# A change to a kernel

A Trainium2 kernel in raw Bass. Each change is traced through the code before it is run; then its result is given, and at the end why.

## The inputs

From the reference program:

~~~python
D_MODEL = 2048
BATCH = 1
SEQ = 256
DEPTH = 1
HEAD_DIM = 128
SB_HEADS = 8
DSA_HEADS = 8
IDX_HEADS = 16
IDX_DIM = 64
TOPK_MAX = 256
D_FF = 5632
CONV_WIDTH = 3
Q_BLOCK = 128
ROPE_THETA = 10000.0
NORM_EPS = 1e-6
N_MOD = 6
SB_WIDTH = SB_HEADS * HEAD_DIM
DSA_WIDTH = DSA_HEADS * HEAD_DIM
IDX_Q_WIDTH = IDX_HEADS * IDX_DIM
IN_SPLIT_SIZES = (SB_WIDTH, SB_WIDTH, SB_WIDTH, DSA_WIDTH, DSA_WIDTH, DSA_WIDTH,
                  IDX_Q_WIDTH, IDX_DIM, IDX_HEADS, D_MODEL, D_MODEL)
IN_WIDTH = 3 * SB_WIDTH + 3 * DSA_WIDTH + IDX_Q_WIDTH + IDX_DIM + IDX_HEADS + 2 * D_MODEL
N_META = 16
CONV_W = D_MODEL // 2
N_CONV_GROUPS = 16
CONV_K = 3
RWKV_W = D_MODEL // 2
HEAD_N = 64
N_RWKV_HEADS = RWKV_W // HEAD_N
DECAY_LORA = 96
AAA_LORA = 96
GATE_LORA = 256
FFN_K = 3
RMS_EPS = 1e-6
GN_EPS = 64e-5
DECAY_SCALE = math.exp(-0.5)
CONV_COLS = 3 * CONV_W
RWKV_COLS = 3 * RWKV_W + DECAY_LORA + AAA_LORA + GATE_LORA
IN_COLS = CONV_COLS + RWKV_COLS
def setup_inputs(seed=0):
    out = dict(first_inputs(seed))
    for name, value in second_inputs(seed + 1).items():
        if name != "x":
            out[name + "_2"] = value
    return out
def setup_inputs(seed=0):
    import zlib
    import numpy as np
    out = dict(_drawn_inputs(seed))
    spreads = {}
    factors = {'conv_b': 4.674,
     'w_decay_up_2': 8.0,
     'a_up_2': 3.4,
     'k_k_2': 8.0,
     'ln_x_w_2': 2.995,
     'ln_x_b_2': 7.735}
    for name, (base, spread) in spreads.items():
        noise = np.random.default_rng([zlib.crc32(name.encode()), seed]).standard_normal(out[name].shape)
        drawn = base * np.exp(spread * noise) if base else spread * noise
        out[name] = jnp.asarray(drawn.astype(out[name].dtype))
    for name, factor in factors.items():
        out[name] = (out[name] * factor).astype(out[name].dtype)
    return out
~~~

## The kernel

This version passes the check below. Parts that the changes do not touch are left out, as marked.

~~~python
import math
from contextlib import ExitStack
import numpy as np
import concourse.bass as bass
from concourse import mybir
F32 = mybir.dt.float32
F32R = mybir.dt.float32r
I32 = mybir.dt.int32
ACT = mybir.ActivationFunctionType
ALU = mybir.AluOpType
AX = mybir.AxisListType.X
P = 128
# ... lines 13 to 72 left out
STREAM = [("ada", 1, 28, 4, 1), ("sb", 4, 6, 3, 1), ("ki", 1, 2, 2, 3), ("qi", 1, 8, 4, 1), ("dsa", 4, 6, 3, 1),
# ... lines 74 to 92 left out
    count, before = [0] * NSLOT, {}
    for name, iters, units, slots, dmas in STREAM:
        before[name] = list(count)
# ... lines 96 to 99 left out
    count, before = 0, {}
# ... lines 101 to 107 left out
def first(i):
    return isinstance(i, int) and i == 0
# ... lines 110 to 147 left out
def build(nc, A, out):
    before, unit0 = landed_before(), units_before()
    with ExitStack() as ctx:
        cursor = [SBUF_START]
        def sb(name, shape, dt=F32, at=None):
# ... lines 153 to 159 left out
        bank = ctx.enter_context(nc.psum_tensor("bank", [P, 8, 512], F32))
# ... lines 161 to 235 left out
        hi_done, lo_done, used = sem("hi_done"), sem("lo_done"), sem("used")
# ... lines 237 to 250 left out
        z_done, s_done, o_done, zm_done, sp_done, l_done, d_done, w_done = (
            sem(n) for n in ("z_done", "s_done", "o_done", "zm_done", "sp_done", "l_done", "d_done", "w_done"))
        q_read, k_read, v_read, q2_read, k2_read, v2_read = (
            sem(n) for n in ("q_read", "k_read", "v_read", "q2_read", "k2_read", "v2_read"))
# ... lines 255 to 257 left out
        logits_done, max_done, exp_done, probs_done, turned, turned_read, o2_done = (
            sem(n) for n in ("logits_done", "max_done", "exp_done", "probs_done", "turned", "turned_read", "o2_done"))
# ... lines 260 to 288 left out
        def multiplied(eng, phase, u, i):
            eng.wait_ge(used, twice(phase, u, i) + 2)
# ... lines 291 to 294 left out
        def round_half(phase, u, i, h, n=SLOT):
# ... lines 296 to 299 left out
            nc.scalar.activation(half_of(whi, u, h, n), ring[:, u % PLAN[phase][3], h * n // 2:(h + 1) * n // 2], ACT.Copy)\
# ... lines 301 to 316 left out
        def all_read(eng, phase):
            multiplied(eng, phase, PLAN[phase][2] - 1, PLAN[phase][1] - 1)
# ... lines 319 to 332 left out
        def round_x(phase, u, i, srcs):
# ... lines 334 to 338 left out
            for src in srcs:
                n = src.shape[-1]
                last = nc.scalar.activation(xhi[:, u % 2, at:at + n], src, ACT.Copy)
# ... lines 342 to 366 left out
        (yaT, ybT, lowT, qT, kT, vS, s_a, s_b, s_c, s_d, s_e, s_f, small, biasM, tabs128, tabs64) = carve(
# ... lines 368 to 449 left out
        def _(sp):
# ... lines 451 to 509 left out
            phase("dsa", halves_of("dsa", A["w_in"], lambda s: DSA_OFF + s * W, UNIT))
# ... lines 511 to 576 left out
        def hand_act(n, shift=None, before_last=None):
            m = handed["act"]
            handed["act"] += 1
            for k in range(KD):
# ... lines 581 to 583 left out
                if shift is None:
                    ins = nc.scalar.activation(hhi[:, k, 0:n], hT[:, k, 0:n], ACT.Copy)
# ... lines 586 to 599 left out
        def _(pe):
# ... lines 601 to 638 left out
            def attend_values(e, probs):
                o = bank[:, 3, e * T:(e + 1) * T]
                nc.tensor.matmul(o, vS[:, 0, e * HD:(e + 1) * HD], probs[:, e, 0:T], start=True, stop=False)
                return nc.tensor.matmul(o[:, P:T], vS[:, 1, e * HD:(e + 1) * HD], probs[:, e, T:384], start=False, stop=True)
            def sb_scores(i):
                pe.wait_ge(q_read, i)
                pe.wait_ge(k_read, i)
                for e in range(2):
                    z = bank[:, 4 + e, :]
                    nc.tensor.matmul(z[:, 0:T], kT[:, e, 0:P], qT[:, e, :], start=True, stop=True)
                    nc.tensor.matmul(z[:, T:384], kT[:, e, P:T], qT[:, e, P:T], start=True, stop=True)\
                        .then_inc(z_done, 1)
# ... lines 651 to 658 left out
            def sb_values(i):
                pe.wait_ge(v_read, i)
                for e in range(2):
                    pe.wait_ge(w_done, i * 2 + (e - 1))
                    attend_values(e, s_f).then_inc(o_done, 1)
            def sb(i):
                if not first(i):
                    pe.wait_ge(q_read, i)
# ... lines 667 to 670 left out
                if not first(i):
                    sb_sums(i)
                    pe.wait_ge(v_read, i)
# ... lines 674 to 702 left out
            qi_free = [(k_read, 4), (v_read, 4), (evac["ki"], 2), (evac["qi"], 2)]
# ... lines 704 to 725 left out
            def dsa_scores(i):
                pe.wait_ge(q2_read, i)
                pe.wait_ge(k2_read, i)
                for e in range(2):
                    z = bank[:, 4 + e, :]
                    nc.tensor.matmul(z[:, 0:P], qT[:, e, 0:P], kT[:, e, 0:P], start=True, stop=True)
                    nc.tensor.matmul(z[:, P:384], qT[:, e, P:T], kT[:, e, :], start=True, stop=True)\
# ... lines 733 to 740 left out
            def dsa_values(i):
                pe.wait_ge(v2_read, i)
                for e in range(2):
                    pe.wait_ge(turned_read, i * 2 + (e - 1))
                    attend_values(e, s_f).then_inc(o2_done, 1)
            def dsa(i):
                if not first(i):
                    pe.wait_ge(q2_read, i)
                    project("dsa", 0, i, False, 0)
                    dsa_scores(i)
                    project("dsa", 1, i, False, 1)
                    dsa_turns(i)
                    pe.wait_ge(v2_read, i)
                    project("dsa", 2, i, True, 2)
# ... lines 755 to 760 left out
                project("dsa", 0, i, False, 0, between=dots_between)
                project("dsa", 1, i, False, 1)
                project("dsa", 2, i, True, 2)
                pe.wait_ge(relu_done, IDX_HEADS)
            repeat(pe, 4, dsa)
# ... lines 766 to 1201 left out
            for j in range(KW):
                pe.wait_ge(y_squared, j + 1)
                last = nc.tensor.matmul(bank[0:RH, 2, 0:NMIX], pick_heads(j), kk[:, j, MIX_AT:NT], start=j == 0, stop=j == KW - 1)
            last.then_inc(kk_summed, 1)
            pe.wait_ge(kk_inverse, 2)
            for j in range(KW):
                for e in range(2):
                    last = nc.tensor.matmul(bank[e * RN:(e + 1) * RN, j, 0:NMIX],
                                            const("ident")[0:RH, 2 * j + e:2 * j + e + 1].to_broadcast([RH, RN]), y_heads,
                                            start=True, stop=True)
                last.then_inc(kk_spread, 1)
            phase_end(pe, 17, meet=False)
            def mix(i):
                for u in range(8):
                    pe.wait_ge(x_lo, x_number("mix2", u, i) + 1)
                    w = parts(u, 2, W)
                    for k in range(2):
                        is_split(pe, "mix2", u, k, i)
                        for m in range(KW):
                            if u == 0 and k == 0:
                                if first(i):
                                    pe.wait_ge(kk_scaled, KW + m + 1)
                                else:
                                    pe.wait_ge(evac["mix2"], i * KW + (m + 1 - KW))
                            last = threefold(bank[:, m, 0:NMIX], [x[:, k, m * P:(m + 1) * P] for x in w],
                                             [x[:, u % 2, k * NMIX:(k + 1) * NMIX] for x in (xhi, xlo)], u == 0 and k == 0,
                                             u == 7 and k == 1)
                        last.then_inc(used, 1)
            repeat(pe, 2, mix)
            phase_end(pe, 18, meet=False)
            norm_pe(pe, NMIX, free=(evac["mix2"], KW + 2), added=True)
            keep_warm(1, 12)
            phase_end(pe, 19, meet=False)
            phase_end(pe, 20, meet=False)
            handed_on[0] += 1
            linear("up2", lambda s: (hx[:, :, :, META - HALO:NT], T + HALO, False) if s % 2 == 0 else
                   (hx[:, :, :, META:NT], T, True), sums=2)
            phase_end(pe, 21)
            by_rows("down2")
            phase_end(pe, 22, meet=False)
            norm_pe(pe, T, free=(tile_done, TOLD["down2"] + 2), free_squares=2)
            phase_end(pe, 23)
        @block.scalar
        def _(act):
            step = Steps(act, act_step)
            act.wait_ge(c_landed, 16)
            nc.scalar.activation(c_all, c_all, ACT.Silu).then_inc(c_ready, 1)
            act.wait_ge(ones_set, 1)
            act.wait_ge(x_loaded, 16)
            load_root_table()
            square_tiles(T, range(KD), lambda k: x1[:, k, :])
            norm_root(act, T)
            act.wait_ge(c_ready, 1)
            for n in range(2):
                nc.scalar.activation(c_chunk[n], c_all[:, n * LATE:(n + 1) * LATE], ACT.Copy).then_inc(c_ready, 1)
            act.wait_ge(params_in, 16)
            hand_act(T, mod[:, 0, :], lambda: round_unit("sb", 0, 0))
            round_unit("sb", 1, 0)
            phase_end(act, 1, meet=False)
            phase_end(act, 2, meet=False)
            def sine(n):
                act.wait_ge(angle_done, n + 1)
                dst = (tabs128[:, n % 2, 0:T], tabs64[:, n % 2, :])[n // 2]
                nc.scalar.activation(dst, turns[:, n, :], ACT.Sin).then_inc(sines, 1)
            def attended(i, o_sem, yT):
                act.wait_ge(o_sem, i * 2)
                nc.scalar.activation(tile(yT, i * 2 - 2), bank[:, 3, 0:T], ACT.Copy)
                nc.scalar.activation(tile(yT, i * 2 - 1), bank[:, 3, T:2 * T], ACT.Copy).then_inc(o_read, 1)
            def sb_softplus(i):
                for e in range(2):
                    act.wait_ge(zm_done, i * 2 + (e - 1))
                    step(nc.scalar.activation(s_b[:, e, :], s_a[:, e, :], ACT.Abs))
                    step(nc.scalar.activation(s_c[:, e, :], s_b[:, e, :], ACT.Exp, scale=-1.0))
                    nc.scalar.activation(s_d[:, e, :], s_c[:, e, :], ACT.Ln, bias=ones[:, 0:1]).then_inc(l_done, 1)
            def sb_weights(i):
                for e in range(2):
                    act.wait_ge(d_done, i * 2 + (e - 1))
                    nc.scalar.activation(s_f[:, e, :], s_b[:, e, :], ACT.Exp).then_inc(w_done, 1)
            def sb(i, last):
                if not first(i):
# ... lines 1282 to 1287 stand in the diff
                    sine(0)
# ... lines 1289 to 1297 stand in the diff
                else:
                    sine(2)
                    sine(3)
            rotated(act, 4, sb)
            step.leave(3)
            sb_softplus(4)
            ahead(round_unit, "ki", 0, True)
            sb_weights(4)
            for u in range(2, 8):
                round_unit("qi", u, 0)
                if u == 3:
                    attended(4, o_done, yaT)
            def head_relus(h0, h1):
                for h in range(h0, h1):
                    act.wait_ge(dots_done, h + 1)
                    if h >= 2:
                        act.wait_ge(relu_used, h - 1)
                    nc.scalar.activation(relu[:, (h % 2) * 384:(h % 2 + 1) * 384], bank[:, dots_bank(h), 0:384], ACT.Relu,
                                         scale=IDX_D ** -0.5 * IDX_HEADS ** -0.5).then_inc(relu_done, 1)
            def dsa_exps(i):
                for e in range(2):
                    act.wait_ge(max_done, i * 2 + (e - 1))
                    nc.scalar.activation(s_b[:, e, 0:P], s_a[:, e, 0:P], ACT.Exp, bias=small[:, 8 * e:8 * e + 1],
                                         accum_out=small[:, 8 * e + 2:8 * e + 3])
                    nc.scalar.activation(s_b[:, e, P:384], s_a[:, e, P:384], ACT.Exp, bias=small[:, 8 * e + 1:8 * e + 2],
                                         accum_out=small[:, 8 * e + 3:8 * e + 4]).then_inc(exp_done, 1)
            def dsa_turned(i):
                for e in range(2):
                    act.wait_ge(turned, i * 2 + (e - 1))
                    nc.scalar.activation(s_f[:, e, :], bank[:, 6 + e, 0:384], ACT.Copy).then_inc(turned_read, 1)
            round_unit("dsa", 0, 0)
            head_relus(0, 8)
            round_unit("dsa", 1, 0)
            head_relus(8, 12)
            def dsa(i, last):
                round_unit("dsa", 2, i)
                if first(i):
                    head_relus(12, 16)
                round_unit("dsa", 3, i)
                if not first(i):
                    dsa_exps(i)
                round_unit("dsa", 4, i)
                round_unit("dsa", 5, i)
                if not first(i):
# ... lines 1342 to 1347 stand in the diff
            rotated(act, 4, dsa)
            def merge(i, last):
                if first(i):
                    act.wait_ge(y_lo, 1)
                    act.dma_start(c_merge, A["c_rows"][:, 2 * LATE:D]).then_inc(c_landed, 16)
                    dsa_exps(4)
                    act.wait_ge(c_landed, 32)
                    nc.scalar.activation(c_merge, c_merge, ACT.Silu).then_inc(c_ready, 1)
                else:
                    act.wait_ge(merged, i * 2)
                for s in range(2):
                    for u in (2, 3) if s == 0 else (4, 5):
                        round_unit("merge", u, i)
                    if first(i) and s == 0:
                        dsa_turned(4)
                    multiplied(act, "merge", 2 * s + 1, i)
                    for t in range(2):
                        nc.scalar.activation(gates[:, 2 * s + t, :], bank[:, (GATE_A, GATE_B)[s], t * T:(t + 1) * T], ACT.Sigmoid)\
                            .then_inc(merge_read[2 + s], 1)
                if first(i):
                    attended(4, o2_done, ybT)
                    act.wait_ge(o_read, 8)
                    nc.scalar.activation(ybs[:, :, 0, :], ybT, ACT.Copy).then_inc(y_hi, 1)
                ahead(round_unit, "merge", i, last)
            rotated(act, 8, merge)
            phase_end(act, 6, stands_for=4)
            def by_rows_act(phase, src):
                _, count, per, _, _ = PLAN[phase]
                def body(i, last):
                    if first(i):
                        for u in range(2):
                            round_x(phase, u, i, src(u, i))
                    for u in range(2, per):
                        round_x(phase, u, i, src(u, i))
                        round_unit(phase, u, i)
                    for u in range(2):
                        if not last:
                            round_x(phase, u, i + 1, src(u, i + 1))
                            round_unit(phase, u, i + 1)
                    if last and phase in AFTER:
                        round_unit(AFTER[phase], 0, 0)
                        round_half(AFTER[phase], 1, 0, 0)
                rotated(act, count, body)
            by_rows_act("wo", lambda u, i: [tile(mergedT, i * 4 + u)])
            load_root_table()
            square_tiles(T, range(KD), lambda k: x1[:, k, :], lambda k: act.wait_ge(tile_done, TOLD["wo"] + k + 1))
            norm_root(act, T)
            round_half("up", 1, 0, 1)
            phase_end(act, 7, meet=False)
            hand_act(T, mod[:, 3, :])
            phase_end(act, 8)
            def linear_act(phase, read, roots=None):
                _, count, per, _, _ = PLAN[phase]
                def body(i, last):
                    crossed = phase in CROSSED and first(i)
                    if crossed:
                        for u in range(2, 5):
                            round_unit(phase, u, i)
                        if roots:
                            token_roots(roots)
                        round_unit(phase, 5, i)
                        read(0, i)
                        read(1, i)
                    for s in range(2 if crossed else 0, per // 2):
                        if s < per // 2 - 1:
                            round_unit(phase, 2 * s + 2, i)
                            round_unit(phase, 2 * s + 3, i)
                        else:
                            ahead(round_unit, phase, i, last)
                        read(s, i)
                rotated(act, count, body)
            def up(s, i):
                if s == 0 and not first(i):
                    act.wait_ge(acted, i * 4)
                multiplied(act, "up", last_unit("up", s, i), i)
                for t in range(2):
                    q = 2 * s + t
                    nc.scalar.activation(cv[:, q, 0:T], bank[:, q, T:2 * T], ACT.Copy).then_inc(rest_copied, 1)
                for t in range(2):
                    q = 2 * s + t
# ... lines 1428 to 1439 left out
            nc.scalar.activation(hhi[:, :, 0:META], hT[:, :, 0:META], ACT.Copy).then_inc(h_meta, 1)
            by_rows_act("down", lambda u, i: [tile(actT, i * 4 + u)])
            phase_end(act, 10, meet=False)
            def hand_raw(ready, src, dst, g, then=None):
                for f in range(KD):
                    act.wait_ge(tile_done, ready + f + 1)
                    nc.scalar.activation(dst(hhi, f), src(f), ACT.Copy, scale=g[:, f:f + 1]).then_inc(h_hi, 1)
# ... lines 1447 to 1466 left out
            def rkv(s, i):
                for t in range(2):
# ... lines 1469 to 1472 left out
                    nc.scalar.activation(tile(zr, f), zt[:, t, :], ACT.Copy, scale=m).then_inc(own_done, 1)
# ... lines 1474 to 1478 left out
            def lora(s, i):
                for t, (dst, src, m) in enumerate(lora_parts[2 * s:2 * s + 2]):
                    act.wait_ge(z_ready, 3 * KW + 2 * s + t + 1)
                    nc.scalar.activation(dst, src, ACT.Copy, scale=m).then_inc(own_done, 1)
# ... lines 1483 to 1512 left out
            def exps_first():
                act.wait_ge(zeroed, 3)
                nc.scalar.activation(vM[:, :, 0:META], tiles[:, V_AT:V_AT + KW, 0:META], ACT.Copy).then_inc(exps_done, 1)
# ... lines 1516 to 1522 left out
            def copy_w1(g, l):
                n = level_at(g, l)
                act.wait_ge(w1_done, n + 1)
                nc.scalar.activation(W1.rearrange("p a t -> p (a t)"), bank[:, 0, :], ACT.Copy).then_inc(w1_ready, 1)
            def copy_tokens(g, k):
                act.wait_ge(tok_done, 4 * g + k + 1)
                b = (5, 6, 7, 5)[k] if g == 0 else 3 + k % 2
                if k == 3:
                    ins = nc.scalar.activation(XA[:, :, C:P], bank[:, b, :].rearrange("p (j t) -> p j t", j=8), ACT.Copy)
                else:
                    ins = nc.scalar.activation((tB, tK, tV)[k], bank[:, b, :], ACT.Copy)
                ins.then_inc(tok_ready, 1)
            def copy_xl(g):
                act.wait_ge(xl_done, g + 1)
                nc.scalar.activation(XA[:, :, 0:C], bank[:, 3, :].rearrange("p (j t) -> p j t", j=8), ACT.Copy).then_inc(xl_ready, 1)
            def copy_um(g):
                if g == 0:
                    act.wait_ge(um_done, 2)
                    nc.scalar.activation(UM[:, :, 0:C], bank[:, 4, :].rearrange("p (j t) -> p j t", j=8), ACT.Copy).then_inc(um_ready, 2)
                    return
                for half in range(2):
                    act.wait_ge(um_done, 2 * g + half + 1)
                    nc.scalar.activation(UM[:, 4 * half:4 * half + 4, :], bank[:, 4 + half, :].rearrange("p (j t) -> p j t", j=4),
                                         ACT.Copy).then_inc(um_ready, 1)
            def copy_y(g):
                act.wait_ge(y_done, g + 1)
                if g == 0:
                    nc.scalar.activation(yM[:, :, 0:META], bank[:, 6, :].rearrange("p (j t) -> p j t", j=8)[:, :, 0:META], ACT.Copy)\
                        .then_inc(y_read, 1)
                    return
                for s in range(2):
                    ins = nc.scalar.activation(by_slot(tiles[:, pairs_of(R_AT, g), META:NT], s),
                                               bank[:, 6 + s, 0:T].rearrange("p (a b t) -> p a b t", a=2, b=2), ACT.Copy)
# ... lines 1556 to 1565 left out
            for g in range(1, NG):
# ... lines 1567 to 1579 left out
                if not more:
                    act.wait_ge(bonus_ready, NG - 1)
                    nc.scalar.activation(tiles[:, R_AT:R_AT + KW, 0:META], yM[:, :, 0:META], ACT.Copy)
# ... lines 1583 to 1586 left out
            def copy_gates(js):
                for j in js:
                    act.wait_ge(gate_tiles, j + 1)
                    nc.scalar.activation(y_gate[:, j, :], bank[:, j % 3, 0:NMIX], ACT.Copy).then_inc(gate_copied, 1)
# ... lines 1591 to 1640 left out
            def up2(s, i):
                if s == 0 and not first(i):
                    act.wait_ge(evac["up2"], i * 8)
                if s % 2 == 0:
                    for t in range(2):
                        act.wait_ge(gate_scaled, i * 4 + (s + t + 1))
                        nc.scalar.activation(cv[:, 2 * s + t, 0:T], cv[:, 2 * s + t + 2, HALO:T + HALO], ACT.Copy,
                                             scale=pcol("conv_ffn", 4 * i + (s + t + 2 * KF))).then_inc(tap2_done, 1)
                else:
                    multiplied(act, "up2", last_unit("up2", s, i), i)
                    for t in range(2):
                        nc.scalar.activation(us[:, 2 * s + t, :], bank[:, 2 * s + t, T:2 * T], ACT.Copy).then_inc(rest2_copied, 1)
# ... lines 1653 to 1665 left out
        def _(dve):
# ... lines 1667 to 1681 left out
                step(nc.vector.tensor_scalar(angles[:, 0, :], posf, const("invf")[:, f:f + 1], None, ALU.mult))
                step(nc.vector.tensor_scalar(angles[:, 1, :], angles[:, 0, :], 1 / (2 * math.pi), 0.25 if cosine else 0.0,
                                             ALU.mult, ALU.add))
                step(nc.vector.tensor_scalar(angles[:, 1, :], angles[:, 1, :], ROUND, -ROUND, ALU.add, ALU.add))
                for c in (C1, C2, C3):
                    step(nc.vector.scalar_tensor_tensor(angles[:, 0, :], angles[:, 1, :], -c, angles[:, 0, :], ALU.mult, ALU.add))
                step(nc.vector.tensor_scalar(angles[:, 0, :], angles[:, 0, :], math.pi / 2 if cosine else 0.0, EDGE,
                                             ALU.add, ALU.min))
                nc.vector.tensor_scalar(turns[:, n, :], angles[:, 0, :], -EDGE, None, ALU.max).then_inc(angle_done, 1)
            flat = mod[:].rearrange("p a k -> p (a k)")
            dve.wait_ge(c_ready, 1)
            for u in range(2 * KD):
                if u < ADA_FIRST:
                    dve.wait_ge(early_landed[u], 16)
                    row = ada_first[:, u, :]
                else:
                    arrived(dve, "ada", u - ADA_FIRST, 0)
                    row = ring[:, (u - ADA_FIRST) % NSLOT, :]
                nc.vector.scalar_tensor_tensor(row, row, 1.0, c_all, ALU.mult, ALU.mult,
                                               accum_out=mod[:, u % 2, u // 2:u // 2 + 1]).then_inc(ada_used, 1)
                if u == 5:
                    dve.wait_ge(x_loaded, 16)
                    dve.wait_ge(params_in, 16)
                    norm_inverse(dve, T, step)
                k0 = u // 8 * 4
                if u == 2 * KD - 1:
                    rest_unit("sb", 0, 0)
                if u % 8 == 7:
                    ks = slice(k0, k0 + 4)
                    dve.wait_ge(ada_used, u + 1)
                    step.mark(nc.vector.tensor_tensor(mod[:, 0, ks], mod[:, 0, ks], param("b_ada", k0, k0 + 4), ALU.add))
                    step(nc.vector.tensor_tensor(mod[:, 1, ks], mod[:, 1, ks], param("b_ada", KD + k0, KD + k0 + 4), ALU.add))
                    step(nc.vector.scalar_tensor_tensor(gain[:, 0, ks], mod[:, 1, ks], 1.0, param("g_mix", k0, k0 + 4), ALU.add, ALU.mult))
                    for k in range(k0, k0 + 4):
                        hand_scaled(x1, gain[:, 0, :], T, k)
                if u % 8 == 1 and u > 8:
                    for k in range(k0 - 4, k0):
                        hand_rest(T, mod[:, 0, :], k)
            for k in range(KD - 4, KD):
                hand_rest(T, mod[:, 0, :], k)
            handed["dve"] += 1
            rest_unit("sb", 1, 0)
            dve.wait_ge(pos_in, 16)
            dve.wait_ge(consts_in, 16)
            phase_end(dve, 1, meet=False)
            phase_end(dve, 2, meet=False)
            turn(0)
            turn(1)
            dve.wait_ge(c_ready, 3)
            def late_sum(b, j, c, cs, at):
                n = j % NSLOT
                dve.wait_ge(late_landed[n], b * (16 * KD // NSLOT) + 16 * (j // NSLOT + 1))
                to = late_sums[:, c, at:at + 1] if isinstance(at, int) else late_sums[:, c, bass.ds(at, 1)]
                nc.vector.scalar_tensor_tensor(late_ring[:, n, :], late_ring[:, n, :], 1.0, cs, ALU.mult, ALU.mult,
                                               accum_out=to).then_inc(late_used, 1)
            def late(c, i, j0, j1):
                for j in range(j0, j1):
                    late_sum(i + 4 * c, j, c, c_chunk[c], i * KD + j)
            def late_merge(i, j0, j1):
                for j in range(j0, j1):
                    late_sum(i + 8, j, 2 + j % 2, c_merge[:, j % 2 * LATE:(j % 2 + 1) * LATE], i * 8 + j // 2)
            def sb_masked(i):
                for e in range(2):
                    dve.wait_ge(z_done, i * 2 + (e - 1))
                    nc.vector.scalar_tensor_tensor(s_a[:, e, :], bank[:, 4 + e, 0:384], SCALE, past, ALU.mult, ALU.add)\
                        .then_inc(zm_done, 1)
            def sb_softplus(i):
                for e in range(2):
                    dve.wait_ge(l_done, i * 2 + (e - 1))
                    dve.wait_ge(zm_done, i * 2 + (e - 1))
                    nc.vector.scalar_tensor_tensor(s_e[:, e, :], s_a[:, e, :], 0.0, s_d[:, e, :], ALU.max, ALU.add)\
                        .then_inc(sp_done, 1)
            def sb_differences(i):
                for e in range(2):
                    dve.wait_ge(s_done, i * 2 + (e - 1))
                    nc.vector.tensor_tensor(s_b[:, e, :], s_a[:, e, :], bank[:, 6 + e, 0:384], ALU.subtract)\
                        .then_inc(d_done, 1)
                dve.wait_ge(d_done, i * 2)
            def sb(i, last):
                rest_unit("sb", 2, i)
# ... lines 1762 to 1785 stand in the diff
                    turn(3)
            rotated(dve, 4, sb)
            def rope(dst, src, n, tabs, half, done, count):
                sin, cos = tabs[:, 0, 0:n], tabs[:, 1, 0:n]
                a, b = ropeA[:, 0:n], ropeB[:, 0:n]
                for lo in range(0, P, 2 * half):
                    mid, hi = lo + half, lo + 2 * half
                    nc.vector.tensor_tensor(a[lo:mid, :], src[mid:hi, :], sin[mid:hi, :], ALU.mult)
                    last = nc.vector.tensor_tensor(a[mid:hi, :], src[lo:mid, :], sin[lo:mid, :], ALU.mult)
                step.mark(last)
                step(nc.vector.tensor_tensor(b, src, cos, ALU.mult))
                nc.vector.tensor_tensor(dst, a, b, ALU.add).then_inc(done, 1)
                dve.wait_ge(done, count)
            sb_masked(4)
            late(1, 0, 0, 4)
            dve.wait_ge(sines, 4)
            step(nc.vector.tensor_scalar(tabs128[:, 0, 0:T], tabs128[:, 0, 0:T], const("sign")[:, 0:1], None, ALU.mult))
            step.mark(nc.vector.tensor_scalar(tabs64[:, 0, :], tabs64[:, 0, :], const("sign")[:, 1:2], None, ALU.mult))
            for n in range(2):
                step(nc.vector.tensor_copy(tabs128[:, n, T:2 * T], tabs128[:, n, 0:T]))
            sb_softplus(4)
            rest_unit("qi", 0, 0)
            sb_differences(4)
            rest_unit("qi", 1, 0)
            multiplied(dve, "ki", 1, 0)
            rope(kiT, bank[:, 0, 0:T], T, tabs64, 32, evac["ki"], 1)
            nc.vector.tensor_copy(head_weights, bank[0:IDX_HEADS, 0, T:2 * T]).then_inc(wi_copied, 1)
            def rope_pair(s):
                multiplied(dve, "qi", 2 * s + 1, 0)
                for t in range(2):
                    q = 2 * s + t
                    rope(qiT[:, q, :], bank[:, QI_BANK[s], t * T:(t + 1) * T], T, tabs64, 32, evac["qi"], q + 1)
            for s in range(3):
                rest_unit("qi", 2 * s + 2, 0)
                rest_unit("qi", 2 * s + 3, 0)
                if s == 1:
                    dve.wait_ge(wi_turned, 1)
                    nc.vector.tensor_copy(small[:, 0:2 * IDX_HEADS], bank[:, 4, 0:2 * IDX_HEADS]).then_inc(evac["ki"], 1)
                rope_pair(s)
                late(1, 0, 4 * s + 4, 4 * s + 8)
            score, other = s_a[:, 0, :], s_a[:, 1, :]
            def head_scores(h0, h1):
                for h in range(h0, h1):
                    if h == 0:
                        dve.wait_ge(evac["ki"], 2)
                        step(nc.vector.memset(score, 0.0))
                    dve.wait_ge(relu_done, h + 1)
                    x = relu[:, (h % 2) * 384:(h % 2 + 1) * 384]
                    step.mark(nc.vector.scalar_tensor_tensor(score[:, 0:P], x[:, 0:P], small[:, h:h + 1], score[:, 0:P],
                                                             ALU.mult, ALU.add))
                    nc.vector.scalar_tensor_tensor(score[:, P:384], x[:, P:384], small[:, IDX_HEADS + h:IDX_HEADS + h + 1],
                                                   score[:, P:384], ALU.mult, ALU.add).then_inc(relu_used, 1)
                    dve.wait_ge(relu_used, h + 1)
            def top_rounds(r0, r1):
                for n in range(r0, r1):
                    src, dst = (score, other) if n % 2 == 0 else (other, score)
                    for lo, hi, m in ((0, P, 40), (P, 384, 48)):
                        step.mark(nc.vector.max(small[:, m:m + 8], src[:, lo:hi]))
                    step.wait()
                    for lo, hi, m in ((0, P, 40), (P, 384, 48)):
                        step.mark(nc.vector.match_replace(dst[:, lo:hi], small[:, m:m + 8], src[:, lo:hi], TAKEN))
                    step.wait()
            taken = biasM[:, 0, :]
            head_scores(0, 4)
            rest_unit("dsa", 0, 0)
            head_scores(4, 8)
            rope_pair(3)
            rest_unit("dsa", 1, 0)
            head_scores(8, 12)
            rest_unit("dsa", 2, 0)
            head_scores(12, IDX_HEADS)
            rest_unit("dsa", 3, 0)
            step(nc.vector.scalar_tensor_tensor(score, seen, UNSEEN / NEG, score, ALU.mult, ALU.add))
            rest_unit("dsa", 4, 0)
            top_rounds(0, 1)
            rest_unit("dsa", 5, 0)
            top_rounds(1, 3)
            rest_unit("dsa", 0, 1)
            multiplied(dve, "dsa", 1, 0)
            rope(qT[:].rearrange("p a t -> p (a t)"), bank[:, 0, :], 2 * T, tabs128, 64, q2_read, 1)
            rest_unit("dsa", 1, 1)
            multiplied(dve, "dsa", 5, 0)
            nc.vector.tensor_copy(vS[:].rearrange("p a t -> p (a t)"), bank[:, 2, :]).then_inc(v2_read, 1)
            rope(kT[:].rearrange("p a t -> p (a t)"), bank[:, 1, :], 2 * T, tabs128, 64, k2_read, 1)
            top_rounds(3, TOPK // 8)
            step(nc.vector.tensor_scalar(taken, score, TAKEN, None, ALU.is_equal))
            step(nc.vector.tensor_scalar(taken, taken, -NEG, NEG, ALU.mult, ALU.add))
            step(nc.vector.tensor_tensor(taken, taken, seen, ALU.add))
            def dsa_masked(i):
                for e in range(2):
                    dve.wait_ge(logits_done, i * 2 + (e - 1))
                    step(nc.vector.scalar_tensor_tensor(s_a[:, e, :], bank[:, 4 + e, 0:384], SCALE, taken, ALU.mult, ALU.add))
                    nc.vector.tensor_reduce(small[:, 8 * e:8 * e + 1], s_a[:, e, 0:P], AX, ALU.max, negate=True)
                    nc.vector.tensor_reduce(small[:, 8 * e + 1:8 * e + 2], s_a[:, e, P:384], AX, ALU.max, negate=True)\
                        .then_inc(max_done, 1)
            def dsa_probs(i):
                for e in range(2):
                    dve.wait_ge(exp_done, i * 2 + (e - 1))
                    step(nc.vector.reciprocal(small[:, 8 * e + 4:8 * e + 6], small[:, 8 * e + 2:8 * e + 4]))
                    step.mark(nc.vector.tensor_scalar(s_c[:, e, 0:P], s_b[:, e, 0:P], small[:, 8 * e + 4:8 * e + 5], None, ALU.mult))
                    nc.vector.tensor_scalar(s_c[:, e, P:384], s_b[:, e, P:384], small[:, 8 * e + 5:8 * e + 6], None, ALU.mult)\
                        .then_inc(probs_done, 1)
            def dsa(i, last):
                step.begin(i - 1, 10)
                rest_unit("dsa", 2, i)
                late(1, i, 0, 4)
                rest_unit("dsa", 3, i)
                dsa_masked(i)
                multiplied(dve, "dsa", 1, i)
                rope(qT[:].rearrange("p a t -> p (a t)"), bank[:, 0, :], 2 * T, tabs128, 64, q2_read, i + 1)
                rest_unit("dsa", 4, i)
                dsa_probs(i)
                late(1, i, 4, 8)
                rest_unit("dsa", 5, i)
                multiplied(dve, "dsa", 3, i)
# ... lines 1901 to 1909 stand in the diff
                dsa(i, False)
            dsa(3, True)
            step.leave(3)
            dve.wait_ge(y_hi, 1)
            nc.vector.tensor_tensor(yas[:, :, 1, :], yaT, yas[:, :, 0, :].bitcast(F32), ALU.subtract).then_inc(y_lo, 1)
            def merge(i, last):
                if first(i):
                    dsa_masked(4)
                    dsa_probs(4)
                for u in range(2, 6):
                    rest_unit("merge", u, i)
                    if first(i) and u == 2:
                        dve.wait_ge(c_ready, 4)
                    if first(i) and u == 5:
                        dve.wait_ge(y_hi, 2)
                        nc.vector.tensor_tensor(ybs[:, :, 1, :], ybT, ybs[:, :, 0, :].bitcast(F32), ALU.subtract).then_inc(y_lo, 1)
                    late_merge(i, 4 * (u - 2), 4 * (u - 1))
                for s in range(2):
                    multiplied(dve, "merge", 4 + s, i)
                    for t in range(2):
                        dve.wait_ge(merge_read[2 + s], i * 2 + (t + 1))
                        nc.vector.tensor_tensor(gates[:, 2 * s + t, :], gates[:, 2 * s + t, :],
                                                bank[:, (OUT_A, OUT_B)[s], t * T:(t + 1) * T], ALU.mult).then_inc(merge_read[s], 1)
                    if s == 0:
                        rest_unit("merge", 0, i + 1) if not last else rest_unit("wo", 0, 0)
                for t in range(2):
                    dve.wait_ge(merge_read[1], i * 2 + (t + 1))
                    nc.vector.tensor_tensor(tile(mergedT, i * 2 + t), gates[:, t, :], gates[:, 2 + t, :],
                                            ALU.add).then_inc(merged, 1)
                rest_unit("merge", 1, i + 1) if not last else rest_unit("wo", 1, 0)
            rotated(dve, 8, merge)
            dve.wait_ge(late_used, 16 * KD)
            late_mod = flat[:, 2 * KD:6 * KD]
            step.mark(nc.vector.tensor_tensor(late_mod, late_sums[:, 0, :], late_sums[:, 1, :], ALU.add))
            step(nc.vector.tensor_tensor(late_sums[:, 2, :], late_sums[:, 2, :], late_sums[:, 3, :], ALU.add))
            step(nc.vector.tensor_tensor(late_mod, late_mod, late_sums[:, 2, :], ALU.add))
            step(nc.vector.tensor_tensor(late_mod, late_mod, param("b_ada", 2 * KD, 6 * KD), ALU.add))
            nc.vector.scalar_tensor_tensor(gain[:, 1, :], mod[:, 4, :], 1.0, param("g_ffn"), ALU.add, ALU.mult)
            nc.vector.tensor_scalar(mod[:, 2, :], mod[:, 2, :], 1.0, None, ALU.add)
            step(nc.vector.tensor_scalar(mod[:, 5, :], mod[:, 5, :], 1.0, None, ALU.add))
            phase_end(dve, 6, stands_for=4)
            def by_rows_dve(phase, src):
                _, count, per, _, _ = PLAN[phase]
                def body(i, last):
                    if first(i):
                        for u in range(2):
                            rest_x(phase, u, i, src(u, i))
                    for u in range(2, per):
                        rest_x(phase, u, i, src(u, i))
                        rest_unit(phase, u, i)
                    for u in range(2):
                        if not last:
                            rest_x(phase, u, i + 1, src(u, i + 1))
                            rest_unit(phase, u, i + 1)
                    if last and phase in AFTER:
                        rest_unit(AFTER[phase], 0, 0)
                rotated(dve, count, body)
            def add_gated(phase, gate):
                for f in range(KD):
                    if f == 0:
                        first_half_read(dve, phase)
                    if f == KW:
                        all_read(dve, phase)
                    nc.vector.scalar_tensor_tensor(x1[:, f, :], bank[:, f // 2, (f % 2) * T:(f % 2 + 1) * T], gate[:, f:f + 1],
                                                   x1[:, f, :], ALU.mult, ALU.add).then_inc(tile_done, 1)
            by_rows_dve("wo", lambda u, i: [tile(mergedT, i * 4 + u)])
            add_gated("wo", mod[:, 2, :])
            rest_half("up", 1, 0, 0)
            norm_inverse(dve, T, step)
            phase_end(dve, 7, meet=False)
            for at in range(KD + 3):
                if at < KD:
                    hand_scaled(x1, gain[:, 1, :], T, at)
                if at == 6:
                    rest_half("up", 1, 0, 1)
                if at >= 3:
                    hand_rest(T, mod[:, 3, :], at - 3)
            handed["dve"] += 1
            phase_end(dve, 8)
            def linear_dve(phase, read, inverses=None):
# ... lines 1990 to 2091 left out
            def rkv(s, i):
                multiplied(dve, "rkv", last_unit("rkv", s, i), i)
# ... lines 2094 to 2106 left out
            def lora(s, i):
                multiplied(dve, "lora", 2 * s + 1, 0)
# ... lines 2109 to 2175 left out
            for k in range(48):
# ... lines 2177 to 2180 left out
                if quarter == 3 and s < 2:
                    multiplied(dve, "conv2", 2 * s + 1, i)
# ... lines 2183 to 2190 left out
                if quarter == 3 and s == 2:
                    multiplied(dve, "conv2", 5, i)
# ... lines 2193 to 2253 left out
                step(nc.vector.tensor_tensor(Gs[g % 2], NLs[g % 2][:, :, C:P], over(const("first"), 8), ALU.mult))
# ... lines 2255 to 2381 left out
            def mix(i, last):
# ... lines 2383 to 2410 left out
                multiplied(dve, "mix2", 7, i)
# ... lines 2412 to 2439 left out
            def up2(s, i):
                if s % 2 == 0:
                    multiplied(dve, "up2", last_unit("up2", s, i), i)
# ... lines 2443 to 2599 left out
~~~

## The check

Each version is built for the chip and then run in the instruction-level simulator with its race detector on. The run must end, and the outputs must be finite and agree with the reference within bounds. A version can fail by a data race, a semaphore race, a deadlock, NaN or inf, wrong values, a read of memory that it has not written, or a refusal by the build. The simulator fills memory that was never written with NaN and refuses most reads of bytes that still belong to an earlier tile.

## Change 1, to the kernel above

~~~diff
--- before.py
+++ after.py
@@ -1282,6 +1282,10 @@
                     step.begin(i - 1, 4)
                 round_unit("sb", 2, i)
                 round_unit("sb", 3, i)
+                multiplied(act, "sb", 1, i)
+                if not first(i):
+                    act.wait_ge(z_done, i * 2)
+                nc.scalar.activation(qT[:].rearrange("p a t -> p (a t)"), bank[:, 0, :], ACT.Copy).then_inc(q_read, 1)
                 if not first(i):
                     sb_softplus(i)
                 else:
@@ -1289,9 +1293,15 @@
                     sine(1)
                 round_unit("sb", 4, i)
                 round_unit("sb", 5, i)
+                multiplied(act, "sb", 3, i)
+                nc.scalar.activation(kT[:].rearrange("p a t -> p (a t)"), bank[:, 1, :], ACT.Copy).then_inc(k_read, 1)
                 if not first(i):
                     sb_weights(i)
                 ahead(round_unit, "sb", i, last)
+                multiplied(act, "sb", 5, i)
+                if not first(i):
+                    act.wait_ge(o_done, i * 2)
+                nc.scalar.activation(vS[:].rearrange("p a t -> p (a t)"), bank[:, 2, :], ACT.Copy).then_inc(v_read, 1)
                 if not first(i):
                     attended(i, o_done, yaT)
                     step.end()
@@ -1342,6 +1352,9 @@
                     dsa_turned(i)
                 ahead(round_unit, "dsa", i, last)
                 if not first(i):
+                    multiplied(act, "dsa", 5, i)
+                    act.wait_ge(o2_done, i * 2)
+                    nc.scalar.activation(vS[:].rearrange("p a t -> p (a t)"), bank[:, 2, :], ACT.Copy).then_inc(v2_read, 1)
                     attended(i, o2_done, ybT)
                 if last:
                     nc.scalar.activation(yas[:, :, 0, :], yaT, ACT.Copy).then_inc(y_hi, 1)
@@ -1762,24 +1775,16 @@
                 rest_unit("sb", 3, i)
                 if not first(i):
                     sb_masked(i)
-                multiplied(dve, "sb", 1, i)
-                nc.vector.tensor_copy(qT[:].rearrange("p a t -> p (a t)"), bank[:, 0, :]).then_inc(q_read, 1)
                 late(0, i, 0, 4)
                 rest_unit("sb", 4, i)
                 if not first(i):
                     sb_softplus(i)
                 late(0, i, 4, 8)
                 rest_unit("sb", 5, i)
-                multiplied(dve, "sb", 3, i)
-                nc.vector.tensor_copy(kT[:].rearrange("p a t -> p (a t)"), bank[:, 1, :]).then_inc(k_read, 1)
                 if not first(i):
                     sb_differences(i)
                 late(0, i, 8, 12)
                 ahead(rest_unit, "sb", i, last)
-                multiplied(dve, "sb", 5, i)
-                if not first(i):
-                    dve.wait_ge(o_done, i * 2)
-                nc.vector.tensor_copy(vS[:].rearrange("p a t -> p (a t)"), bank[:, 2, :]).then_inc(v_read, 1)
                 late(0, i, 12, KD)
                 if first(i):
                     turn(2)
@@ -1901,9 +1906,6 @@
                 rope(kT[:].rearrange("p a t -> p (a t)"), bank[:, 1, :], 2 * T, tabs128, 64, k2_read, i + 1)
                 late(1, i, 8, 12)
                 ahead(rest_unit, "dsa", i, last)
-                multiplied(dve, "dsa", 5, i)
-                dve.wait_ge(o2_done, i * 2)
-                nc.vector.tensor_copy(vS[:].rearrange("p a t -> p (a t)"), bank[:, 2, :]).then_inc(v2_read, 1)
                 late(1, i, 12, KD)
                 step.end()
             with dve.Fori(1, 3) as i:
~~~

### Trace

1. Hunks in order.
 - ACT `sb`, after unit 3: adds waits on `used` and `z_done`, and a copy of bank 0 to `qT` that increments `q_read`.
 - ACT `sb`, after unit 5: adds a wait on `used`, and a copy of bank 1 to `kT` (`k_read`). After `ahead` it adds waits on `used` and `o_done`, and a copy of bank 2 to `vS` (`v_read`).
 - ACT `dsa`, trips 1 to 3: adds waits on `used` and `o2_done`, and a copy of bank 2 to `vS` (`v2_read`).
 - DVE `sb`: drops the q, k and v copies and their waits, `o_done` among them.
 - DVE `dsa`: drops the v copy and the waits on `used` and `o2_done`. The DVE copy for trip 0, before the loop, stays.

2. Operands. Each copy reads 512 fp32 columns of one bank and writes 2*T = 512 columns per partition. ScalarE may read PSUM and write SBUF. The ACT copies of bank 3 in `attended` have the same form, and ACT already writes matmul operands such as `s_f` and `hhi`. No buffer is added.

3. `qT` on ACT. Trip 0: `multiplied(act, "sb", 1, 0)` waits until PE has finished units 0 and 1, which fill bank 0. No scores have run, so no reader of `qT` exists. The copy makes `q_read` 1. Trip 1: `act.wait_ge(z_done, 2)` needs both heads of `sb_scores(1)`, and these are the last readers of the old `qT`. Trip 3: `z_done` 6, then `q_read` 4. `sb_scores(4)` waits `q_read` 4. Could the increment to i+1 meet PE's wait for i? It comes after `z_done` i*2, whose matmuls stand behind that wait. Closed.

4. `kT`. Its readers are the same matmuls of `sb_scores(i)`. ACT has already waited `z_done` i*2 earlier in the trip, so no second wait is needed. `multiplied(act, "sb", 3, i)` covers the writes to bank 1. PE waits `k_read` i in `sb_scores`. Ordered both ways.

5. `vS` in `sb`. Trip 0 has no old reader. At trip 1, `o_done` 2 means that `attend_values` has finished for both heads, and its second matmul reads `vS[:, 1, ...]`. Bank 2 is protected by `pe.wait_ge(v_read, i)` before the third projection. Trip 3 gives `v_read` 4, and both `sb_values(4)` and `qi_free` ask for 4. The totals agree.

6. Does the new place on ACT close a cycle? Take trip 1.
 - Before the q copy, ACT has rounded units 2 and 3. Units 0 and 1 were rounded by the previous `ahead`, and DVE's `ahead` supplied their low parts without any wait on the copies of trip 1. `z_done` 2 needs q and k of trip 0 only.
 - `sb_softplus` on ACT then needs `zm_done`. DVE gives it in `sb_masked(1)`, right after `rest_unit("sb", 3, 1)`, whose high half has been issued.
 - The k copy needs `used` of unit 3, so low parts 2 and 3. DVE makes both before `sb_masked`.
 - `sb_weights` needs `d_done`, which follows `s_done`. `sb_sums(1)` needs `sp_done`, hence `l_done`, which ACT incremented before rounding unit 4.
 - The v copy needs units 4 and 5. PE's third projection waits `v_read` 1, from trip 0. DVE makes low part 5 after its `sb_softplus`, with `l_done` already given. `o_done` 2 needs `w_done`, which ACT gave before `ahead`.
 No edge returns to a later copy. Lines 667 to 670 and 674 to 702 are left out, so the exact place of `sb_values` is not visible. ACT's `attended(i, o_done, yaT)` already needed the same value at practically the same place.

7. Trip 0 on ACT: `sine(0)` and `sine(1)` wait for `angle_done` 1 and 2, made by DVE before its loop. `sine(2)` and `sine(3)` now follow the v copy. DVE's `turn(2)` and `turn(3)` wait for no copy. Could `turns` or `angles` overlay `qT`, `kT` or `vS`, now written by another engine? `turn(2)` runs after the old DVE copies of q, k and v, and no wait puts it behind PE's reads of them in trip 1. An overlay with the parts that `turn(2)` and `turn(3)` write would have destroyed these values, or raced with PE's reads, in the version that passes. Closed for those parts.

8. What did the removed `dve.wait_ge(o_done, i * 2)` also protect? `sb_differences(i)` writes `s_b`, which ACT's `sb_weights` of the previous trip reads. DVE still waits `l_done` of the current trip. ACT increments it after the previous `attended`, whose `o_done` wait implies through PE that `w_done` was reached. `s_a` is overwritten in `sb_masked` after the previous `dve.wait_ge(d_done, i * 2)`, and ACT's `Abs` read finished before `l_done`. `s_e` is read by the sums, and `s_done` was waited. All stay ordered.

9. `v2_read` has two producers. DVE makes it 1 before its loop and ACT makes it 2, 3 and 4. Can ACT's first increment satisfy a wait meant for DVE's? At trip 1 PE passes `pe.wait_ge(v2_read, 1)` before projecting unit 4. ACT increments only after `multiplied(act, "dsa", 5, 1)` and `o2_done` 2. The latter lies behind `dsa_values(1)`, which also waits `v2_read` 1. Hence DVE's increment, all PE waits for 1, and ACT's increment form a chain. The same chain orders the DVE write of `vS` before the ACT write. At trips 2 and 3 the values are 2 and 3 from ACT alone.

10. Progress in `dsa`. At trip 1 ACT issues `dsa_turned(1)` before `ahead`, so `turned_read` 2 is available to `dsa_values(1)`. PE's third projection needs `v2_read` 1, from DVE. ACT's wait for `o2_done` 2 can therefore be met. At trip 3 `v2_read` becomes 4, the value `dsa_values(4)` waits for.

11. The removed `o2_done` wait on DVE. `s_c` is rewritten by `dsa_probs(i + 1)`, and PE's turns of trip i read it. DVE first passes `exp_done` of trip i+1, which ACT gives after its waits for `turned` and `o2_done` of trip i. `s_a` and the bias columns of `small` are read by ACT's exps of trip i, and `dsa_probs(i)` waits for their `exp_done`. `qT` and `kT` are rewritten by `rope` after `dsa_masked(i)` waits `logits_done` i*2. Closed.

12. Handover from `sb` to `dsa`. DVE's first `rope` into `qT` and `kT` now overwrites ACT's data. `sb_masked(4)` waits `z_done` 8, behind PE's waits for `q_read` and `k_read` 4. For `vS`, the visible order is `sb_values(4)` behind `v_read` 4 and `multiplied(dve, "dsa", 5, 0)` behind later PE work. The Trainium skill's TensorE page says that matmuls start and complete in program order, so that increment covers the old reads. The PE code placing `sb_values(4)` is left out, but the wait on DVE is unchanged.

13. PSUM collisions. The Trainium skill's PSUM page makes even two readers of one bank and quadrant an error. While ACT reads banks 0, 1 or 2 in `sb`, DVE reads banks 4 to 7. PE rewrites banks 0 to 2 only after the matching `q_read`, `k_read` or `v_read` wait. In `dsa`, DVE's ropes read banks 0 and 1 and ACT reads bank 2. After `sb`, DVE's read of bank 0 follows the PE work of "ki", which `sb_scores(4)` places behind `q_read` 4. For "merge", the PE lines are left out; an unchanged count of `v2_read` still serves them.

14. Weighing. No fault follows from the printed lines. The riskiest access is ACT's write of `vS` in `dsa` trip 1, over a tile written by DVE and with a semaphore of two producers. `act.wait_ge(o2_done, i * 2)` closes it, behind PE's wait for `v2_read` 1. What remains is the unseen PE lines, which could lean on DVE's order in some other way. The forecast is a pass.

Verdict before the run: it passes the check (chance of passing: 87 in 100).

### Result

The version passed the check. It also gave the right result on a Trainium2 chip.

## Why change 1 passed

A near version failed with a data race:

~~~text
RaceCondition: Single-core race (core 0)
WRITE(work_77) without proper synchronization with prior op READ(work_77) which is PE instruction #419, but this WRITE is only synchronized with PE instructions through #418.
Prior Instruction I-1430 :  PE Matmult wait:S[k_read]>=R[PE_PE_repeat_fori_1312_i_snap_1315] out=[dt.float32@bank_set+2048:[[4096, 128], [1, 256]]] in=[dt.float32@work_77_set+8192:[[18432, 128], [1, 256]], dt.float32@work_77_set+8704:[[18432, 128], [1, 128]]] start_tensor_calc=True stop_tensor_calc=True tile_size=(128, 128) tile_position=(0, 0) 
[cut]
~~~

From that version to this one:

~~~diff
--- before.py
+++ after.py
@@ -1284,4 +1284,6 @@
                 round_unit("sb", 3, i)
                 multiplied(act, "sb", 1, i)
+                if not first(i):
+                    act.wait_ge(z_done, i * 2)
                 nc.scalar.activation(qT[:].rearrange("p a t -> p (a t)"), bank[:, 0, :], ACT.Copy).then_inc(q_read, 1)
                 if not first(i):
~~~

The easiest place to break is ACT's new copy into `qT`. `multiplied(act, "sb", 1, i)` shows only that PE has filled bank 0 with the new projection. It says nothing of `sb_scores(i)`, which still reads the previous trip's `qT`.

The near version differs only in lacking `act.wait_ge(z_done, i * 2)`. Its message names the prior read: PE #419, a Matmult waiting on `k_read`, with output at +2048, 256 columns wide, and inputs 256 and 128 wide. That fits head 0's `z[:, 0:T]` in bank 4 (4 × 512), with `qT[:, e, :]` as the 256-wide input. The write was ordered only through #418, likely the last projection matmul counted by `used`. The printed part does not name the writer; it is likely the ACT copy to `qT`.

The rule is the message's: a write must be ordered after a prior read on another engine. `z_done` rises on the second matmul of each head, so the value 2i covers both heads of `sb_scores(i)`.

`kT` is covered by the same wait, and also through `zm_done` in `sb_softplus`. `vS` has its own `o_done` and `o2_done` waits. `v2_read` has two producers, but PE's waits put DVE's increment before ACT's first.

The trace in hindsight. The forecast was right. Step 3 decided it: it ties the new `qT` write to `z_done` i*2 and finds both heads' reads behind it, exactly the line that the near version lacks. Step 14 ranks the `vS` write of `dsa` trip 1 as riskiest; no run printed here tests its wait.



Steps 6, 12 and 13 rested partly on left-out PE lines: the body of `sb_sums`, the place of `sb_values`, and what frees the banks before "ki" and "merge". The pass settles, for this build, that the simulator found no cycle or race there. The correct chip result is a separate observation.

To carry over. When a copy into a single-buffered matmul operand moves to another engine, check that the new engine itself waits, directly or through a chain, for the last matmuls that read the old contents; a wait for the PSUM source being full does not cover them where PE issues them after the matmuls that fill that source.
